# A change to a kernel

A Trainium2 kernel in raw Bass for eight cores. Each change is traced through the code before it is run; then its result is given, and at the end why.

## The inputs

From the reference program:

~~~python
D_MODEL = 1024
BATCH = 16
SEQ = 2048
DEPTH = 4
D_FF = 2816
FFN_RES_WEIGHT = 0.5
CONV_A_CH = 512
CONV_A_WIDTH = 31
CONV_B_CH = 512
CONV_B_WIDTH = 3
NSA_HEADS = 16
NSA_KV_GROUPS = 1
NSA_HEADS_PER_GROUP = NSA_HEADS // NSA_KV_GROUPS
HEAD_DIM = 64
CMP_BLOCK = 32
CMP_STRIDE = 16
CMP_HIDDEN = 128
SLC_BLOCK = 64
SLC_TOPK = 16
WINDOW = 512
Q_BLOCK = 128
POOL_WINDOWS = (2, 4, 8, 16)
POOL_GROUP_CH = 64
POOL_CH = len(POOL_WINDOWS) * POOL_GROUP_CH
REL_BUCKETS = 32
REL_MAX_DIST = 128
DN_ALPHA = (2 * DEPTH) ** 0.25
DN_BETA = (8 * DEPTH) ** -0.25
N_EVEN = (DEPTH + 1) // 2
N_ODD = DEPTH // 2
EVEN_IN = 2 * CONV_A_CH + 3 * CONV_B_CH
EVEN_OUT = CONV_A_CH + CONV_B_CH
NSA_Q = NSA_HEADS * HEAD_DIM
KV_W = NSA_KV_GROUPS * HEAD_DIM
NSA_GATES = 3 * NSA_HEADS
ODD_IN = NSA_Q + 6 * KV_W + NSA_GATES + POOL_CH
ODD_OUT = NSA_Q + POOL_CH
NEG_INF = -1e30
FORCE = 1e30
kernel_name = 'hybrid_conv_nsa_pool_macaron'
def setup_inputs(seed: int = 0) -> dict:
    key = jax.random.key(seed)
    keys = iter(jax.random.split(key, 40))
    def nrm(shape, scale):
        return jax.random.normal(next(keys), shape, jnp.float32) * scale
    D = D_MODEL
    return {
        'x': nrm((BATCH, SEQ, D), 1.0),
        'c': nrm((BATCH, D), 1.0),
        'ada_w': nrm((DEPTH, D, 9 * D), 0.2 * D ** -0.5),
        'ada_b': nrm((DEPTH, 9 * D), 0.02),
        'ln_g': 1.0 + nrm((DEPTH, 3, D), 0.02),
        'ln_b': nrm((DEPTH, 3, D), 0.02),
        'ffn_w_gate': nrm((DEPTH, 2, D, D_FF), D ** -0.5),
        'ffn_w_up': nrm((DEPTH, 2, D, D_FF), D ** -0.5),
        'ffn_w_down': nrm((DEPTH, 2, D_FF, D), DN_BETA * D_FF ** -0.5),
        'ev_w_in': nrm((N_EVEN, D, EVEN_IN), D ** -0.5),
        'ev_conv_a_w': nrm((N_EVEN, CONV_A_WIDTH, CONV_A_CH), CONV_A_WIDTH ** -0.5),
        'ev_conv_a_b': nrm((N_EVEN, CONV_A_CH), 0.02),
        'ev_norm_a_g': 1.0 + nrm((N_EVEN, CONV_A_CH), 0.02),
        'ev_norm_a_b': nrm((N_EVEN, CONV_A_CH), 0.02),
        'ev_conv_b_w': nrm((N_EVEN, CONV_B_WIDTH, CONV_B_CH), CONV_B_WIDTH ** -0.5),
        'ev_w_out': nrm((N_EVEN, EVEN_OUT, D), DN_BETA * EVEN_OUT ** -0.5),
        'od_w_in': nrm((N_ODD, D, ODD_IN), D ** -0.5),
        'od_cmp_pe_k': nrm((N_ODD, CMP_BLOCK, HEAD_DIM), 0.1),
        'od_cmp_pe_v': nrm((N_ODD, CMP_BLOCK, HEAD_DIM), 0.1),
        'od_cmp_w1_k': nrm((N_ODD, CMP_BLOCK * HEAD_DIM, CMP_HIDDEN), (CMP_BLOCK * HEAD_DIM) ** -0.5),
        'od_cmp_w2_k': nrm((N_ODD, CMP_HIDDEN, HEAD_DIM), CMP_HIDDEN ** -0.5),
        'od_cmp_w1_v': nrm((N_ODD, CMP_BLOCK * HEAD_DIM, CMP_HIDDEN), (CMP_BLOCK * HEAD_DIM) ** -0.5),
        'od_cmp_w2_v': nrm((N_ODD, CMP_HIDDEN, HEAD_DIM), CMP_HIDDEN ** -0.5),
        'od_pool_w': nrm((N_ODD, len(POOL_WINDOWS), POOL_GROUP_CH, POOL_GROUP_CH), POOL_GROUP_CH ** -0.5),
        'od_pool_scale': 1.0 + nrm((N_ODD, POOL_CH), 0.1),
        'od_w_out': nrm((N_ODD, ODD_OUT, D), DN_BETA * ODD_OUT ** -0.5),
        'rel_bias': nrm((REL_BUCKETS, NSA_HEADS), 0.5),
    }
~~~

## The kernel

This version passes the check below. Parts that the changes do not touch are left out, as marked.

~~~python
import heapq
import math
import numpy as np
import concourse.bass as bass
import concourse.mybir as mybir
from concourse.bass_utils import run_bass_kernel_spmd
F32 = mybir.dt.float32
BF16 = mybir.dt.bfloat16
AF = mybir.ActivationFunctionType
ALU = mybir.AluOpType
AX = mybir.AxisListType
D = 1024
S = 2048
NT = S // 128
DFF = 2816
NJ = DFF // 128
DEPTH = 4
NST = 3 * DEPTH
# ... lines 19 to 40 left out
        self.eng, self.fns, self.dur, self.prio, self.preds, self.nbytes = eng, fns, dur, prio, preds, nbytes
        self.cost = 1.0
class Prog:
# ... lines 44 to 52 left out
        self.ops = []
# ... lines 54 to 57 left out
        self.psum = nc.alloc_psum_tensor("psum", [128, 4096], F32)
    def _handle(self, space, name, shape, dt, off):
        key = (space, off, tuple(shape), str(dt))
# ... lines 61 to 70 left out
    def tile(self, name, shape, dt, off, space="sb"):
        n = int(np.prod(shape[1:])) * (2 if dt == BF16 else 4)
        h = self._handle(space, name, shape, dt, off)
        lo, hi = off, off + n
        deps, keep = set(), []
        for t in self.live[space]:
            segs, hit = [], False
            for a, b in t.segs:
                if a < hi and lo < b:
                    hit = True
                    if a < lo:
                        segs.append((a, lo))
                    if hi < b:
                        segs.append((hi, b))
                else:
                    segs.append((a, b))
            if hit:
                deps |= t.frontier()
                t.segs = segs
                t.dead = True
            if t.segs:
                keep.append(t)
        t = Tile(h, deps, [(lo, hi)])
        keep.append(t)
        self.live[space] = keep
        return t
# ... lines 97 to 101 left out
    def op(self, eng, dur, fns, r=(), w=(), prio=None, after=(), nbytes=0):
# ... lines 103 to 143 left out
    def dma(self, q, out, in_, nbytes, r=(), w=(), prio=None, after=(), transpose=False, cost=1.0, **kw):
        if transpose:
            f = lambda e: e.dma_start_transpose(out=out, in_=in_)
        else:
            f = lambda e: e.dma_start(out=out, in_=in_, **kw)
        i = self.op(q, 4.1e-6 * nbytes if transpose else 0.0, f, r, w, prio, after, nbytes)
        self.ops[i].cost = cost
        return i
# ... lines 152 to 161 left out
    def schedule(self):
        ops = self.ops
# ... lines 164 to 179 left out
        while True:
# ... lines 181 to 193 left out
            while f and f[0][0] <= best:
                _, i = heapq.heappop(f)
                heapq.heappush(rd, (ops[i].prio, i))
            _, i = heapq.heappop(rd)
# ... lines 198 to 220 left out
    def emit(self):
        nc, ops = self.nc, self.ops
        E = {"pe": nc.tensor, "act": nc.scalar, "dve": nc.vector, "pool": nc.gpsimd, "sp": nc.sync}
        sems, idx = [], {}
        for e in ("pe", "act", "dve", "pool"):
            idx[e] = len(sems)
            sems.append(nc.alloc_semaphore("s_" + e))
        base = {}
        for q, n in self.NSLOT.items():
            base[q] = len(sems)
            for j in range(n):
                sems.append(nc.alloc_semaphore("d_%s%d" % (q, j)))
# ... lines 233 to 235 left out
        last = [None] * n
# ... lines 237 to 239 left out
        for i in self.order:
            o = ops[i]
            e, eng = o.eng, E[o.eng]
# ... lines 243 to 261 left out
            for _, p in need:
                q = ops[p]
                if sn[q.slot] < q.cnt:
                    waits.append((q.slot, q.cnt))
                    np.maximum(sn, q.vc, out=sn)
            for s, c in waits[:0:-1]:
                eng.wait_ge(sems[s], c)
# ... lines 269 to 296 left out
class Ring:
    def __init__(self, P, name, shape, dt, off, n, space="sb"):
        self.P, self.name, self.shape, self.dt, self.n, self.space = P, name, shape, dt, n, space
        size = int(np.prod(shape[1:])) * (2 if dt == BF16 else 4)
        size = (size + 31) // 32 * 32
        self.offs = [off + i * size for i in range(n)] if not isinstance(off, (list, tuple)) else list(off)
        self.n = len(self.offs)
        self.i = 0
    def next(self):
        o = self.offs[self.i]
# ... lines 307 to 312 stand in the diff
            [(1, 0, 0), (1, 0, 1), (1, 2, 0), (1, 2, 1)]]
for _p in range(1, 6):
    for _k in (1, 0, 2):
        MODBANKS.append([(2 * _p + q // 2, _k, q % 2) for q in range(4)])
class Build:
    def __init__(self, stages=NST):
        self.nstages = stages
        nc = self.nc = bass.Bass("TRN2", target_bir_lowering=False)
        self.P = Prog(nc)
        self.inputs()
        self.common()
        self.gate = ()
        self.prologue()
        self.marks = []
        for s in range(stages):
            l, sub = divmod(s, 3)
# ... lines 329 to 338 left out
        return self.nc.dram_tensor(name, list(shape), F32, kind="ExternalInput").ap()
    def dint(self, name, shape, dt=F32):
        return self.P.dram(self.nc.dram_tensor(name, list(shape), dt, kind="Internal").ap())
    def mm(self, mms, r, w, dur=None, prio=None, after=(), part=0):
        if part and len(mms) > part:
            for i in range(0, len(mms), part):
                m = mms[i:i + part]
                self.mm(m, r, w, dur and dur * len(m) / len(mms), prio, after)
            return self.lastpe
        fns = []
        tot = 0.0
        for (o, l, rh, st, sp) in mms:
            fns.append(lambda e, o=o, l=l, rh=rh, st=st, sp=sp: e.matmul(o, l, rh, start=st, stop=sp, skip_group_check=True))
        if dur is None:
            n = 1
            for d in mms[0][2].shape[1:]:
                n *= d
            dur = len(mms) * max((n + 5) / 2400.0, 0.025)
        self.lastpe = self.P.op("pe", dur, fns, r, w, prio, after)
        return self.lastpe
# ... lines 359 to 365 left out
    def tt(self, out, in0, in1, op, r, w, n, eng="dve", rate=None, prio=None):
        rate = rate or (1.06e-3 if eng == "dve" else 2.2e-3)
        return self.P.op(eng, 0.15 + n * rate, lambda e: e.tensor_tensor(out=out, in0=in0, in1=in1, op=op), r, w, prio)
    def ts(self, out, in0, s1, s2, op0, op1, r, w, n, eng="dve", rate=1.06e-3, prio=None):
        if op1 is None:
            f = lambda e: e.tensor_scalar(out=out, in0=in0, scalar1=s1, scalar2=None, op0=op0)
        else:
            f = lambda e: e.tensor_scalar(out=out, in0=in0, scalar1=s1, scalar2=s2, op0=op0, op1=op1)
        return self.P.op(eng, 0.15 + n * rate, f, r, w, prio)
    def stt(self, out, in0, sc, in1, op0, op1, r, w, n, eng="dve", prio=None):
        return self.P.op(eng, 0.16 + n * 1.09e-3 + (1.1e-3 * n if eng == "pool" else 0), lambda e: e.scalar_tensor_tensor(out=out, in0=in0, scalar=sc, in1=in1, op0=op0, op1=op1), r, w, prio)
    def cp(self, out, in_, r, w, n, eng="dve", rate=1.1e-3, prio=None):
        if eng == "act":
            return self.P.op("act", 0.172 + n * 0.833e-3, lambda e: e.copy(out=out, in_=in_), r, w, prio)
        return self.P.op(eng, 0.15 + n * rate, lambda e: e.tensor_copy(out=out, in_=in_), r, w, prio)
    def ms(self, ap, val, w, eng="pool", n=64):
        return self.P.op(eng, 0.1 + n * 1e-3, lambda e: e.memset(ap, val), (), w)
    def bank(self, b, n=1):
        return self.P.tile("ps", (128, 512 * n), F32, b * 2048, "ps")
    def inputs(self):
        d = self.din
        self.x_d = d("x", (2, S, D))
# ... lines 388 to 392 left out
        self.wgu_d = d("wgu", (8, NJ, 128, 2048))
# ... lines 394 to 418 left out
        self.tabM_t = nc.dram_tensor("tabM", [16, 128, 384], BF16, kind="Internal")
        self.tabM = self.P.dram(self.tabM_t.ap())
        self.out = self.P.dram(nc.dram_tensor("out", [2, S, D], F32, kind="ExternalOutput").ap())
# ... lines 422 to 428 stand in the diff
        o = BASE + 161792
        self.xin = Ring(P, "xin", (128, D), F32, o, 3); o += 3 * 4096
        self.zr = Ring(P, "z", (128, D), F32, o, 3); o += 3 * 4096
        self.hbr = Ring(P, "hb", (128, D), BF16, o, 2); o += 2 * 2048
        self.vo = {}
        for n in ("G", "A1", "A0", "lg", "lb"):
            self.vo[n] = o
# ... lines 436 to 440 left out
        self.smtop = o
# ... lines 442 to 461 stand in the diff
        return c
    def mod_g(self, bank, psb):
        ps = psb()
        yield from self.mod_mms(bank, ps)
        c = self.mod_load(bank)
        self.tt(c[:, 0:512], ps[:, 0:512], c[:, 0:512], ALU.add, [ps, c], [c], 512)
# ... lines 468 to 493 stand in the diff
        P.dma("sp", x[0:33, 0:16], self.rbx_d[:, :], 2112, w=[(x, 0)])
        P.dma("sp", x[0:33, 16:400], self.ohp_d[:, :], 50688, w=[(x, 1)])
        for h8 in range(2):
            r = self.xin.next()
            rb = r[0:33, :].rearrange("p (h n) -> p h n", h=8)
            self.cp(rb, x[0:33, h8 * 8:h8 * 8 + 8].unsqueeze(2).to_broadcast([33, 8, 128]), [x], [r], 1024)
            for h in range(0, 8, 2):
                t = self.hbr.next()
                for i in range(2):
                    ps = psb()
                    self.mm([(ps[:, 0:384], rb[:, h + i, :], x[0:33, 16:400], True, True)], [r, x], [ps], dur=0.7)
                    self.cp(t[:, i * 384:(i + 1) * 384], ps[:, 0:384], [ps], [(t, i)], 384, "act")
                h0 = h8 * 8 + h
                P.dma("sp", self.tabM[h0:h0 + 2].rearrange("h p n -> p h n"), t[:, 0:768].rearrange("p (h n) -> p h n", h=2), 128 * 1536,
                      r=[t], w=[(self.tabM, h0)])
        yield
    def prologue(self):
        P = self.P
        cT = self.P.tile("cT", (128, 8, 2), F32, BASE + 59392)
        zpad = P.tile("zpad", (128, 4, 32), BF16, BASE + 59392 + 64)
        P.dma("sp", cT[:], self.cT_d.rearrange("(k p) b -> p k b", p=128), 8192, w=[cT])
        self.ms(self.condT[:], 0.0, [self.condT], "dve")
        self.act(self.condT[:, :, 0:2], cT[:], AF.Silu, [cT], [self.condT], 16)
        self.ms(zpad[:], 0.0, [zpad], "pool", 128)
# ... lines 518 to 545 stand in the diff
            t = self.P.tile("v" + n, (128, D), F32, self.vo[n])
            self.P.dma("sp", t[:], self.vecd[s, ty, b:b + 1, :].to_broadcast([128, D]), 128 * 4096,
                       r=[(self.vecd, (s, ty, 0)), (self.vecd, (s, ty, 1))], w=[t])
            v[n] = t
        return v
    def wo_load(self, s, b, wo, src, n):
        g = self.vecs(s, b, ("G",), (0,))["G"]
        for c in range(n):
# ... lines 554 to 567 stand in the diff
        P = self.P
        gt = b * NT + t
        rows = slice(t * 128, (t + 1) * 128)
        x = self.xin.next()
        src = self.x_d[b, rows, :] if s == 0 else self.xs[b, rows, :]
        P.dma("sp", x[:], src, 128 * 4096, r=[(self.xs, gt)], w=[x])
        z = self.zr.next()
        sm = self.sm.next()
        acc = (lambda k: dict(accum_out=sm[:, k:k + 1])) if norm == "act" else (lambda k: {})
        for h in range(2):
            hs = slice(h * 512, (h + 1) * 512)
# ... lines 579 to 590 left out
        if norm == "act":
# ... lines 592 to 596 left out
            self.tt(sm[:, 2:3], sm[:, 6:7], sm[:, 5:6], ALU.subtract, [(sm, 5), (sm, 6)], [(sm, 1)], 1)
# ... lines 598 to 601 left out
            P.op("dve", 0.2, lambda e: e.bn_aggr(out=sm[:, 0:2], in_=st[:].rearrange("p (a c) -> p a c", a=2)), [st], [(sm, 0)])
            P.op("dve", 0.15, lambda e: e.tensor_scalar_add(out=sm[:, 2:3], in0=sm[:, 1:2], scalar1=EPS), [(sm, 0)], [(sm, 1)])
# ... lines 604 to 614 stand in the diff
                self.stt(hb[:, h], z[:, h], rs, v["A0"][:, h], ALU.mult, ALU.add, [(z, i), (sm, 2), v["A0"]], [(hb, i)], D // parts)
            P.dma("sp", self.hs[(s + 1) % 2][b, rows, :], hb[:], 128 * 2048, r=[hb], w=[(self.hs[(s + 1) % 2], gt)])
        for i, h in enumerate(hf):
            self.stt(x[:, h], x[:, h], rs, v["lb"][:, h], ALU.mult, ALU.add, [(x, i), (sm, 2), v["lb"]], [(x, i)], D // parts)
        if last:
# ... lines 620 to 627 stand in the diff
        P = self.P
        fi = 2 * l + f
# ... lines 630 to 642 stand in the diff
        NA = 18
        wd = None
        for blk in range(4):
            b = blk // 2
            if blk % 2 == 0:
# ... lines 648 to 659 stand in the diff
                if k not in ats:
                    ats[k] = P.tile("act", (128, {0: 12, 12: NA - 12, NA: NJ - NA}[k], 1024), BF16, ACT_O + k * 2048)
                return ats[k], j - k
# ... lines 663 to 670 stand in the diff
                for u in range(2):
                    for q in range(2):
# ... lines 673 to 679 stand in the diff
                    sg = sgr.next()
                    self.act(sg[:], pss[0, q][:], AF.Silu, [pss[0, q]], [sg], 512)
                    self.tt(ta[:, ja, q * 512:(q + 1) * 512], sg[:], pss[1, q][:], ALU.mult, [sg, pss[1, q]], [(ta, (ja, q))], 512)
                if blk == 0 and j in (6, 9, 12, 15):
                    if wd is None:
                        wd = P.tile("wd", (128, NJ, D), BF16, WD_O)
                    c0 = (j - 6) * 2
                    c1 = min(NJ, c0 + 6)
                    P.dma("pool", wd[:, c0:c1, :], self.w_down[l, f, c0 * 128:c1 * 128, :].rearrange("(c p) d -> p c d", p=128),
# ... lines 689 to 702 stand in the diff
                if j >= 1:
                    while mods and next(mods[0], 1) == 1:
                        mods.pop(0)
            for mg in mods:
# ... lines 707 to 713 stand in the diff
                    for c0 in range(0, NJ, 6):
                        c1 = min(NJ, c0 + 6)
                        self.mm([(y[:], at(j)[0][:, at(j)[1], t * 128:(t + 1) * 128], wd[:, j, h * 512:(h + 1) * 512], j == 0, j == NJ - 1) for j in range(c0, c1)],
                                [(at(j)[0], (at(j)[1], t // 4)) for j in range(c0, c1)] + [(wd, c0)], [y])
                    return y
                self.ln_tail(s, b, t0 + t, yfn, v)
    def wcast(self, fi, j):
        if fi < 8 and j < NJ:
            wb = self.wb[fi % 2]
            self.P.dma("pool", wb[j], self.wgu_d[fi, j], 128 * 8192, w=[(wb, j)], after=self.gate)
    def even(self, s, jl):
        P = self.P
        P.boost = 0
        o = BASE
        hTr = Ring(P, "hTe", (128, 8, 512), BF16, o, 2); o += 16384
# ... lines 729 to 766 left out
        for gg in (1, 0, 3, 4, 2):
# ... lines 768 to 774 left out
        for g8 in range(8):
# ... lines 776 to 780 left out
            hT = hTr.next()
# ... lines 782 to 785 left out
            for c in range(4):
                th = Cc = M = CB = None
                for gg in (1, 0, 3, 4, 2):
                    ps = pr.next()
# ... lines 790 to 797 stand in the diff
                    elif gg == 0:
                        self.stt(U[:, c, :], th[:], 1.0, ps[:], ALU.add, ALU.mult, [th, ps], [(U, c)], 512)
                    elif gg == 3:
                        Cc = Ccr.next()
                        self.cp(Cc[:], ps[:], [ps], [Cc], 512, "act")
                    elif gg == 4:
# ... lines 804 to 818 left out
            for sh in range(4):
                c0 = g * 512 + 4 - sh
# ... lines 821 to 844 left out
            for x in range(2):
                pb = yb.next()
# ... lines 847 to 857 left out
            for t in range(4):
                tc = slice(t * 128, (t + 1) * 128)
                def yfn(h):
                    y = yb.next()
                    hs = slice(h * 512, (h + 1) * 512)
# ... lines 863 to 868 left out
    def odd(self, s, jl):
        P = self.P
        win = self.od_w_in[jl]
        o = BASE
# ... lines 873 to 879 stand in the diff
        bP = P.tile("biasP", (128, 4, 4, 128), BF16, o); o += 4096
        bD = P.tile("biasD", (128, 4, 4, 128), BF16, o); o += 4096
        assert o <= BASE + 59392
# ... lines 883 to 888 left out
        c1 = P.tile("c1", (128, 4), F32, o); o += 32
# ... lines 890 to 895 left out
        wg = P.tile("wg", (128, 8, 48), BF16, o); o += 768
# ... lines 897 to 920 left out
        for _ in range(2):
            ks2.append(P.tile("ksT", (128, S), BF16, o)); o += 4096
            kw2.append(P.tile("kwT", (128, S), BF16, o)); o += 4096
            vs2.append(P.tile("vsw", (128, NT, 2, 65), BF16, o)); o += 4160
# ... lines 925 to 927 left out
        for _ in range(2):
            kc2.append([P.tile("kcT", (128, 128), BF16, o + i * 256) for i in range(2)]); o += 512
            vc2.append(P.tile("vcx", (128, 97), BF16, o)); o += 224
# ... lines 931 to 936 left out
        misc1 = Ring(P, "po", (128, 512), F32, [2048 * i for i in (6, 7)], 2, "ps")
        misc4 = Ring(P, "po", (128, 512), F32, [2048 * i for i in (4, 5, 6, 7)], 4, "ps")
        Sr = Ring(P, "pS", (128, 1024), F32, [0, 4096], 2, "ps")
        pvr = Ring(P, "pv", (128, 512), F32, [8192, 10240], 2, "ps")
        col = lambda c0, n: win[:, c0:c0 + n].rearrange("(k p) n -> p k n", p=128)
        for (d0, c0, n) in ((0, 1024, 128), (128, 1152, 64), (192, 1280, 64)):
            P.dma("pool", wA[:, :, d0:d0 + n], col(c0, n), 1024 * n * 4, w=[(wA, d0)])
        for (d0, c0) in ((0, 1216), (64, 1344)):
            P.dma("pool", wV[:, :, d0:d0 + 64], col(c0, 64), 1024 * 256, w=[(wV, d0)])
        P.dma("pool", wu[:], col(1456, 256), 1 << 20, w=[wu])
        def loads1():
# ... lines 948 to 958 left out
            for b in range(2):
                self.ms(uh2[b][:, :, 0, :], 0.0, [(uh2[b], -1)], "dve", 32)
            self.ms(shb[64:96, :], 0.0, [shb], "dve", 64)
            P.dma("pool", shb[64:81, :], self.shiftbig_d[:, :], 16864, w=[shb])
            P.dma("pool", idb[:], self.ident_d[:, :], 65536, w=[idb])
            for b in range(2):
                for i in range(2):
                    self.ms(kc2[b][i][:], 0.0, [(kc2[b][i], 0), (kc2[b][i], 1)], "dve", 40)
# ... lines 967 to 978 stand in the diff
            for b in range(2):
                self.ms(vs2[b][:, :, :, 64:65], 1.0, [(vs2[b], -1)], "pool", 32)
                self.ms(ks2[b][64:96, :], 0.0, [(ks2[b], "x0")], "pool", 2048)
                self.ms(kw2[b][64:128, :], 0.0, [(kw2[b], "x0")], "pool", 2048)
                P.dma("pool", ks2[b][96:128, :], self.bi_d[:, :], 262144, w=[(ks2[b], "x1")])
            self.ms(wbd[:], 0.0, [wbd], "dve", 256)
            for gi in range(4):
                hh, cc = gi % 2, gi // 2
                P.dma("pool", wbd[hh * 64:(hh + 1) * 64, cc, hh * 64:(hh + 1) * 64], self.od_pool_w[jl, gi], 16384, r=[], w=[wbd])
            P.dma("sp", psc[:], self.od_pool_scale[jl], 1024, w=[psc])
            P.dma("sp", cor[:], self.corrw_d[:, :, :], 16384, w=[cor])
        def loads3():
# ... lines 991 to 994 left out
            P.dma("sp", bb[:], self.bbig_d[:, :], 32768, w=[bb], after=g)
            P.dma("sp", idf[:], self.ident_d[:, :], 65536, w=[idf], after=g)
        def w1_piece(i, ring):
            w = ring.next()
            P.dma("pool", w[:], self.od_w1[jl, :, i * 8:(i + 1) * 8, :], 128 * 4096, w=[w])
            return w
        state = {}
# ... lines 1002 to 1008 stand in the diff
            gs = slice(g * 512, (g + 1) * 512)
            for ch in range(2):
                ps = ring.next()
                self.mm([(ps[:], wA[:, k, ch * 128:(ch + 1) * 128], hT[:, k, :], k == 0, k == 7) for k in range(8)], [wA, hT], [ps], part=2)
                if ch == 0:
                    self.cp(kvc[:, gs], ps[:], [ps], [(kvc, g)], 512, prio=len(P.ops) - 600)
# ... lines 1015 to 1018 left out
            for t in range(4):
                self.mm([(ps[:, t * 128:(t + 1) * 128], hT[:, k, t * 128:(t + 1) * 128], wV[:, k, :], k == 0, k == 7) for k in range(8)],
                        [wV, hT], [(ps, t)], dur=8 * 0.06, part=4)
            self.cp(vs[:, g * 4:g * 4 + 4, :, 0:64], ps[:].rearrange("p (t a d) -> p t a d", t=4, a=2), [ps, (vs, -1)], [(vs, g)], 512, prio=len(P.ops) - 600)
            uh = uh2[b]
            ps = ring.next()
            for c in range(2):
                self.mm([(ps[:, c * 32:(c + 1) * 32], wu[:, k, c * 128:(c + 1) * 128], hT[:, k, :].rearrange("p (a t) -> p a t", a=2)[:, :, 240:256], k == 0, k == 7)
                         for k in range(8)], [wu, hT], [(ps, c)], dur=8 * 0.025)
            self.cp(uh[:, :, 2 * g + 1:2 * g + 3, :], ps[:, 0:64].rearrange("p (c a t) -> p c a t", c=2, a=2), [ps], [(uh, g)], 64, prio=len(P.ops) - 600)
# ... lines 1029 to 1036 stand in the diff
                pa, pb = p0[:, 0:128], p1[:, 0:128]
                pr_ = [p0, p1]
            pp = (pa, pb)
            wring = w1r if b else Ring(P, "w1", (128, 8, 128), BF16, list(w1r.offs) + [w1o, w1o + 2048], 4)
            for i in range(4):
                w = w1_piece(i, wring)
                for j in range(2):
                    ms = []
                    for l8 in range(4 * j, 4 * j + 4):
                        l = i * 8 + l8
                        for r in range(2):
                            R = slice(r * 64, (r + 1) * 64)
                            ms.append((pp[r][:, 0:127], w[R, l8, :], kvc[R, l:l + 2017:16], l == 0, l == 31))
                    if b == 0:
                        for l8 in range(4 * j, 4 * j + 4):
                            l = i * 8 + l8
                            for r in range(2):
                                R = slice(r * 64, (r + 1) * 64)
                                ms.append((pp[r][:, 127:128], w[R, l8, :], peT[R, l:l + 1], False, l == 31))
                    self.mm(ms, [w, kvc, peT], pr_, dur=4 * 0.06)
            for r in range(2):
                if b == 0:
                    self.cp(c1[:, r:r + 1], pp[r][:, 127:128], pr_, [(c1, r)], 1)
                xh, th, hd = xhr.next(), thr.next(), hid.next()
                self.ts(xh[:, 0:127], pp[r][:, 0:127], c1[:, r:r + 1], None, ALU.add, None, pr_ + [(c1, r)], [xh], 127)
                self.act(th[:, 0:127], xh[:, 0:127], AF.Tanh, [xh], [th], 127, scale=0.5)
                self.stt(hd[:, 0:127], th[:, 0:127], 1.0, xh[:, 0:127], ALU.add, ALU.mult, [th, xh], [hd], 127)
                po = ring.next()
                if r == 0:
                    self.mm([(po[0:64, 0:127], w2k[:], hd[:, 0:127], True, True)], [w2k, hd], [po])
                    for x in kc:
                        self.ts(x[0:64, 0:127], po[0:64, 0:127], 0.5, None, ALU.mult, None, [po], [(x, 0)], 127)
                else:
                    self.mm([(po[0:127, 0:64], hd[:, 0:127], w2v[:], True, True)], [w2v, hd], [po])
                    self.ts(vc[0:127, 0:64], po[0:127, 0:64], 0.5, None, ALU.mult, None, [po], [(vc, 0)], 64)
        def qgroup(b, gr, slot, ring):
            if ("hT", b, gr // 2) not in state:
                hT = hTr.next()
                self.load_hT(s, b, gr // 2 * 4, 4, hT[:], hT)
                state["hT", b, gr // 2] = hT
            hT = state["hT", b, gr // 2]
            c0 = (gr % 2) * 256
            cs = slice(c0, c0 + 256)
            q = qt[slot]
            if gr < 4 and slot in dirty:
                dirty.remove(slot)
                self.ms(q[96:128], 0.0, [(q, 0), (q, 1), (q, "s0"), (q, "s1")], "dve", 1100)
# ... lines 1084 to 1091 stand in the diff
                        self.act(qo, qi, AF.Copy, [ps], [(q, c // 4)], 512, scale=0.125, prio=len(P.ops) - 600)
                    else:
                        self.ts(qo, qi, 0.125, None, ALU.mult, None, [ps], [(q, c // 4)], 512, prio=len(P.ops) - 600)
            ps = ring.next()
# ... lines 1096 to 1148 left out
        def evac_fn(b, Q, st, v, need_q):
            AHEAD = 600
            def evac(br, qb, hg, po, pv):
                half, par = divmod(hg, 2)
                hs = slice(4 * half, 4 * half + 4)
# ... lines 1154 to 1159 left out
                pb = len(P.ops) - AHEAD
# ... lines 1161 to 1195 left out
                def yfn(h):
                    yh = misc1.next()
                    hs = slice(h * 512, (h + 1) * 512)
                    for c0 in range(0, 10, 2):
                        self.mm([(yh[:], y[:, c, qs] if c < 2 else oc[:, c - 2, :], wo[:, (c + 8) % 10, hs], c == 0, c == 9) for c in range(c0, c0 + 2)],
                                [y, oc, wo], [yh])
                    return yh
                self.ln_tail(s, b, qb, yfn, v, "dve", 600, 2, True)
# ... lines 1204 to 1209 stand in the diff
        def attention(b, v):
            ks, kw, vs, kc, vc = ks2[b], kw2[b], vs2[b], kc2[b], vc2[b]
# ... lines 1212 to 1236 left out
            LOOK, AHEAD = 2, 600
            def begin(qb):
                st[qb] = dict(acc=self.zr.next(), ih=ihr.next() if qb >= 8 else None)
            def emit_S(si):
# ... lines 1241 to 1247 left out
                ms = []
                for p, (hg, kb, first, last) in enumerate(parts):
                    half, par = divmod(hg, 2)
                    hs = slice(4 * half, 4 * half + 4)
# ... lines 1252 to 1282 left out
            for si, (br, qb, parts) in enumerate(steps):
# ... lines 1284 to 1291 left out
                for p, (hg, kb, first, last) in enumerate(parts):
# ... lines 1293 to 1298 left out
                    self.mm([(pv[:, i, :], pt[:, p * 512 + i * 128:p * 512 + (i + 1) * 128], vap, first and i == 0, last and i == 3)
                             for i in range(4)], [pt] + vr, [po], dur=4 * (nv + 5) / 2400.0, prio=len(P.ops) - AHEAD)
                    if last:
                        evac(br, qb, hg, po, pv)
        for g in (1, 2, 3, 0):
# ... lines 1304 to 1318 stand in the diff
    large = 16 + (np.log(nf / np.float32(16)) / np.float32(math.log(128 / 16)) * np.float32(16)).astype(np.int32)
    return np.where(n < 16, n, np.minimum(large, 31))
def struct_consts():
# ... lines 1322 to 1336 left out
    jl = np.arange(128)[:, None]
# ... lines 1338 to 1348 left out
        for sp in range(64):
# ... lines 1350 to 1375 left out
def make_in_maps(inputs, ncores=8):
# ... lines 1377 to 1383 left out
    for bank, chunks in enumerate(MODBANKS):
        for q, (s, kind, hf) in enumerate(chunks):
            l, sub = divmod(s, 3)
# ... lines 1387 to 1407 left out
    col = lambda a: f(a).reshape(2, 4, 128).transpose(0, 2, 1)
# ... lines 1409 to 1437 left out
~~~

## The check

Each version is built for the chip and then run in the instruction-level simulator with its race detector on. The run must end, and the outputs must be finite and agree with the reference within bounds. A version can fail by a data race, a semaphore race, a deadlock, NaN or inf, wrong values, a read of memory that it has not written, or a refusal by the build. The simulator fills memory that was never written with NaN and refuses most reads of bytes that still belong to an earlier tile. The race detector takes semaphore waits and drains, with what follows from them, as order. Queue order serves between TensorE's matmuls and transposes, except in the row-tile case below; on another engine it does not order a compute instruction's write after an earlier compute instruction's read, whatever the distance. It also counts as data races, when nothing orders them, two engines on one PSUM bank and 32-partition quadrant, reads included; two matmuls from different row tiles of one tiling mode into one bank and quadrant; and two Pool instructions in which different Q7 cores both read or both write the same 16 partitions, the cores being counted from each operand's start partition. A wait on an engine's compute instruction covers its earlier compute instructions. Most reads of SBUF or PSUM bytes last written under another tensor's name are refused, padding included.

## Change 1, to the kernel above

~~~diff
--- before.py
+++ after.py
@@ -307,6 +307,7 @@
         self.i = (self.i + 1) % self.n
         return self.P.tile(self.name, self.shape, self.dt, o, self.space)
 BASE = 16512
+ACT_O, WD_O = BASE + 59392, BASE + 59392 + 45056
 TOP = 229344
 MODBANKS = [[(0, 0, 0), (0, 0, 1), (0, 1, 0), (0, 1, 1)],
             [(1, 1, 0), (1, 1, 1), (0, 2, 0), (0, 2, 1)],
@@ -422,7 +423,7 @@
         self.xs = self.dint("xs", (2, S, D))
         self.hs = [self.dint("hs%d" % i, (2, S, D), BF16) for i in range(2)]
         self.wb = [self.dint("wb%d" % i, (NJ, 128, 2048), BF16) for i in range(2)]
-        self.vecd = self.dint("vecd", (NST, 3, 2, D))
+        self.vecd = self.dint("vecd", (NST, 5, 2, D))
         self.ustk = self.dint("ustk", (2, 512, 32 + S), BF16)
     def common(self):
         P = self.P
@@ -442,20 +443,20 @@
         assert o <= TOP, o
         self.ms(self.mh[:, 0:1], -0.5, [self.mh], "dve")
         self.wa = Ring(P, "wa", (128, 4, 512), BF16, BASE + 149504, 3)
-    def mod_mms(self, bank, ps):
+    def mod_mms(self, bank, ps, ring=None):
         for k in range(8):
-            wa = self.wa.next()
+            wa = (ring or self.wa).next()
             self.P.dma("pool", wa[:], self.ada_p[bank, k].rearrange("p (q n) -> p q n", q=4), 128 * 8192, w=[wa], after=self.gate)
             self.mm([(ps[q * 32:(q + 1) * 32, :], self.condT[:, k, :], wa[:, q, :], k == 0, k == 7) for q in range(4)],
                     [wa, self.condT], [ps], dur=0.26)
             yield
-    def vec_store(self, t, c0, bank, kinds):
+    def vec_store(self, t, c0, bank, kinds, ty=None):
         for q, (s, kind, hf) in enumerate(MODBANKS[bank]):
             if s >= NST or kind not in kinds:
                 continue
-            ty = (2, 1, 0)[kind]
-            self.P.dma("sp", self.vecd[s, ty, :, hf * 512:(hf + 1) * 512], t[q * 32:q * 32 + 2, c0:c0 + 512], 4096,
-                       r=[t], w=[(self.vecd, (s, ty, hf))])
+            y = (2, 1, 0)[kind] if ty is None else ty
+            self.P.dma("sp", self.vecd[s, y, :, hf * 512:(hf + 1) * 512], t[q * 32:q * 32 + 2, c0:c0 + 512], 4096,
+                       r=[t], w=[(self.vecd, (s, y, hf))])
     def mod_load(self, bank):
         c = self.xin.next()
         self.P.dma("sp", c[:], self.modc[bank], 128 * 4096, w=[c])
@@ -468,26 +469,43 @@
         self.stt(c[:, 0:512], c[:, 0:512], 1.0, c[:, 512:1024], ALU.add, ALU.mult, [c], [c], 512)
         self.vec_store(c, 0, bank, (2,))
         yield
-    def mod_sc(self, bank, psb, mixed=False):
-        n = 64 if mixed else 128
-        z = self.zr.next()
+    def mod_scale(self, bank, psb, z, mixed=False):
         ps = psb()
         yield from self.mod_mms(bank, ps)
         c = self.mod_load(bank)
         self.tt(z[:, 0:512], ps[:, 0:512], c[:, 0:512], ALU.add, [ps, c], [z], 512)
-        self.stt(c[:, 512:1024], z[:, 0:512], 1.0, c[:, 512:1024], ALU.add, ALU.mult, [z, c], [c], 512)
+        self.ts(z[:, 0:512], z[:, 0:512], 1.0, None, ALU.add, None, [z], [z], 512)
+        self.tt(c[:, 512:1024], z[:, 0:512], c[:, 512:1024], ALU.mult, [z, c], [c], 512)
         self.vec_store(c, 512, bank, (1, 2))
+        if mixed:
+            self.vec_store(z, 0, bank, (1,), 3)
         yield
+    def mod_shift(self, bank, psb, z, mixed=False):
+        n = 64 if mixed else 128
         ps = psb()
-        yield from self.mod_mms(bank + 1, ps)
-        c = self.mod_load(bank + 1)
+        yield from self.mod_mms(bank, ps)
+        c = self.mod_load(bank)
         self.tt(z[:, 512:1024], ps[:, 0:512], c[:, 0:512], ALU.add, [ps, c], [z], 512)
-        self.stt(c[0:n, 512:1024], z[0:n, 0:512], 1.0, c[0:n, 512:1024], ALU.add, ALU.mult, [z, c], [c], 512)
+        if mixed:
+            self.vec_store(z, 512, bank, (0,), 4)
+        self.tt(c[0:n, 512:1024], z[0:n, 0:512], c[0:n, 512:1024], ALU.mult, [z, c], [c], 512)
         self.tt(c[0:n, 512:1024], z[0:n, 512:1024], c[0:n, 512:1024], ALU.add, [z, c], [c], 512)
         if mixed:
             self.stt(c[64:128, 512:1024], z[64:128, 512:1024], 1.0, c[64:128, 512:1024], ALU.add, ALU.mult, [z, c], [c], 512)
-        self.vec_store(c, 512, bank + 1, (0, 2))
+        self.vec_store(c, 512, bank, (0, 2))
         yield
+    def mod_sc(self, bank, psb):
+        z = self.zr.next()
+        yield from self.mod_scale(bank, psb, z)
+        yield from self.mod_shift(bank + 1, psb, z)
+    def mod_first(self, psb):
+        yield from self.mod_scale(1, psb, self.zr.next(), True)
+    def mod_second(self, psb):
+        z = self.zr.next()
+        self.ms(z[:, 0:512], 0.0, [z], "dve", 512)
+        for hf in range(2):
+            self.P.dma("sp", z[hf * 32:hf * 32 + 2, 0:512], self.vecd[1, 3, :, hf * 512:(hf + 1) * 512], 4096, r=[(self.vecd, (1, 3, hf))], w=[z])
+        yield from self.mod_shift(2, psb, z, True)
     def tables(self, psb):
         P = self.P
         x = self.xin.next()
@@ -518,28 +536,36 @@
         for b in range(2):
             P.dma("sp", self.ustk[b, :, 0:32].rearrange("(c p) t -> p c t", p=128), zpad[:], 32768, r=[zpad], w=[(self.ustk, (b, -1))])
         ps = self.bank(4)
-        for _ in self.mod_mms(0, ps):
-            pass
+        marks = []
+        for _ in self.mod_mms(0, ps, Ring(P, "wa0", (128, 4, 512), BF16, WD_O, 8)):
+            marks.append(self.lastpe)
+        self.gate = (marks[3],)
+        self.late = (marks[5],)
         c = self.mod_load(0)
         self.tt(c[:, 0:512], ps[:, 0:512], c[:, 0:512], ALU.add, [ps, c], [c], 512)
         self.tt(c[:, 0:512], c[:, 0:512], c[:, 512:1024], ALU.add, [c], [c], 512)
         self.vec_store(c, 0, 0, (0, 1))
-    def init_vecs(self, b, offs):
+    def init_vecs(self, s, b, types, offs):
         v = {}
-        for n, ty, o in zip(("A1", "A0"), (1, 2), offs):
+        for n, ty, o in zip(("A1", "A0"), types, offs):
             t = self.P.tile("i" + n, (128, D), F32, o)
-            self.P.dma("sp", t[:], self.vecd[0, ty, b:b + 1, :].to_broadcast([128, D]), 128 * 4096,
-                       r=[(self.vecd, (0, ty, 0)), (self.vecd, (0, ty, 1))], w=[t], after=self.gate)
+            self.P.dma("sp", t[:], self.vecd[s, ty, b:b + 1, :].to_broadcast([128, D]), 128 * 4096,
+                       r=[(self.vecd, (s, ty, 0)), (self.vecd, (s, ty, 1))], w=[t], after=self.gate)
             v[n] = t
         return v
-    def init_h(self, b, t, v):
+    def init_h(self, s, b, t, v, xr=None, hr=None, eng="dve"):
         P = self.P
-        x = self.xin.next()
-        P.dma("sp", x[:], self.x_d[b, t * 128:(t + 1) * 128, :], 128 * 4096, w=[x], after=self.gate)
-        hb = self.hbr.next()
-        self.tt(x[:], x[:], v["A1"][:], ALU.mult, [x, v["A1"]], [x], 1024)
-        self.tt(hb[:], x[:], v["A0"][:], ALU.add, [x, v["A0"]], [hb], 1024)
-        P.dma("sp", self.hs[0][b, t * 128:(t + 1) * 128, :], hb[:], 128 * 2048, r=[hb], w=[(self.hs[0], b * NT + t)])
+        x = (xr or self.xin).next()
+        g = b * NT + t
+        rows = slice(t * 128, (t + 1) * 128)
+        if s == 0:
+            P.dma("sp", x[:], self.x_d[b, rows, :], 128 * 4096, w=[x], after=self.gate)
+        else:
+            P.dma("sp", x[:], self.xs[b, rows, :], 128 * 4096, r=[(self.xs, g)], w=[x], after=self.gate)
+        hb = (hr or self.hbr).next()
+        self.tt(x[:], x[:], v["A1"][:], ALU.mult, [x, v["A1"]], [x], 1024, eng)
+        self.tt(hb[:], x[:], v["A0"][:], ALU.add, [x, v["A0"]], [hb], 1024, eng)
+        P.dma("sp", self.hs[s][b, rows, :], hb[:], 128 * 2048, r=[hb], w=[(self.hs[s], g)])
     def vecs(self, s, b, names, types):
         v = {}
         for n, ty in zip(names, types):
@@ -554,14 +580,14 @@
             x = self.xin.next()
             self.P.dma("sp", x[:], src[c * 128:(c + 1) * 128, :], 128 * 4096, w=[x])
             self.tt(wo[:, c, :], x[:], g[:], ALU.mult, [x, g], [(wo, c)], 1024, "pool")
-    def ln_vecs(self, s, b, gate=True):
+    def ln_vecs(self, s, b, gate=True, nxt=True):
         v = self.vecs(s, b, ("G",), (0,)) if gate else {}
-        if s + 1 < self.nstages:
+        if s + 1 < self.nstages and nxt:
             v.update(self.vecs(s + 1, b, ("A1", "A0"), (1, 2)))
         l, sub = divmod(s, 3)
         for n, src in (("lg", self.ln_g), ("lb", self.ln_b)):
             t = self.P.tile("v" + n, (128, D), F32, self.vo[n])
-            self.P.dma("sp", t[:], src[l, sub:sub + 1, :].to_broadcast([128, D]), 128 * 4096, w=[t])
+            self.P.dma("sp", t[:], src[l, sub:sub + 1, :].to_broadcast([128, D]), 128 * 4096, w=[t], after=self.gate if s == 0 else ())
             v[n] = t
         return v
     def ln_tail(self, s, b, t, yfn, v, norm="act", ahead=60, parts=1, folded=False):
@@ -604,11 +630,12 @@
         P.op("pool", 0.6, lambda e: e.tensor_tensor(out=sm[:, 3:4], in0=sm[:, 2:3], in1=self.mh[:, 0:1], op=ALU.pow), [(sm, 1), self.mh], [(sm, 2)])
         mu, rs = sm[:, 0:1], sm[:, 3:4]
         last = s == self.nstages - 1
-        hb = None if last else self.hbr.next()
+        noh = last or "A1" not in v
+        hb = None if noh else self.hbr.next()
         hf = [slice(i * D // parts, (i + 1) * D // parts) for i in range(parts)]
         for i, h in enumerate(hf):
             self.stt(x[:, h], z[:, h], mu, v["lg"][:, h], ALU.subtract, ALU.mult, [z, (sm, 0), v["lg"]], [(x, i)], D // parts)
-        if not last:
+        if not noh:
             for i, h in enumerate(hf):
                 self.stt(z[:, h], z[:, h], mu, v["A1"][:, h], ALU.subtract, ALU.mult, [z, (sm, 0), v["A1"]], [(z, i)], D // parts)
             for i, h in enumerate(hf):
@@ -620,8 +647,12 @@
             P.dma("sp", self.out[b, rows, :], x[:], 128 * 4096, r=[x], w=[(self.out, gt)])
         else:
             P.dma("sp", self.xs[b, rows, :], x[:], 128 * 4096, r=[x], w=[(self.xs, gt)])
-    def load_hT(self, s, b, t0, n, dst, key=None):
+    def load_hT(self, s, b, t0, n, dst, key=None, step=None):
         H = self.hs[s % 2]
+        if step:
+            for i in range(0, n, step):
+                self.load_hT(s, b, t0 + i, step, dst[:, :, i * 128:(i + step) * 128], (key[0], (key[1], i)))
+            return
         self.P.dma("sp", dst, H[b, t0 * 128:(t0 + n) * 128, :], n * 128 * 2048,
                    r=[(H, b * NT + t) for t in range(t0, t0 + n)], w=[key], transpose=True)
     def ffn(self, s, l, f):
@@ -630,13 +661,12 @@
         hTr = Ring(P, "hT", (128, 8, 1024), BF16, BASE, 2)
         wgr = Ring(P, "wgu", (128, 2, 8, 128), BF16, BASE + 32768, 5)
         sgr = Ring(P, "sg", (128, 512), F32, BASE + 53248, 3)
-        ACT_O, WD_O = BASE + 59392, BASE + 59392 + 45056
         gub = Ring(P, "gu", (128, 512), F32, [0, 2048, 4096, 6144], 4, "ps")
         yb = Ring(P, "y", (128, 512), F32, [8192 + 2048 * i for i in range(4)], 4, "ps")
         wb = self.wb[fi % 2]
         yn = lambda: yb.next()
-        plan = {0: [[self.mod_sc(1, yn, True)], [self.tables(yn)], [self.mod_sc(3, yn)], []],
-                2: [[self.mod_g(5, yn)], [self.mod_sc(6, yn)], [self.mod_g(8, yn)], []],
+        plan = {0: [[self.mod_first(yn)], [], [self.mod_second(yn)], [self.mod_sc(3, yn)]],
+                2: [[self.mod_g(5, yn)], [self.mod_sc(6, yn)], [self.mod_g(8, yn)], [self.tables(yn)]],
                 3: [[], [self.mod_sc(9, yn)], [self.mod_g(11, yn)], []],
                 5: [[], [self.mod_sc(12, yn)], [self.mod_g(14, yn)], []],
                 6: [[], [self.mod_sc(15, yn)], [self.mod_g(17, yn)], []]}.get(s, [[], [], [], []])
@@ -648,12 +678,16 @@
                 v = None
             t0 = (blk % 2) * 8
             if s == 0 and blk == 0:
-                v0 = self.init_vecs(0, (self.vo["A1"], self.vo["A0"]))
+                v0 = self.init_vecs(0, 0, (1, 2), (self.vo["A1"], self.vo["A0"]))
+                xr = Ring(P, "x0", (128, D), F32, ACT_O + 24576, 5)
+                hr = Ring(P, "h0", (128, D), BF16, WD_O + 32768, 4)
                 for t in range(8):
-                    self.init_h(0, t, v0)
+                    self.init_h(0, 0, t, v0, xr, hr, "pool" if t % 4 == 1 else "dve")
             hT = hTr.next()
             for q in range(2):
-                self.load_hT(s, b, t0 + 4 * q, 4, hT[:, :, q * 512:(q + 1) * 512], (hT, q))
+                self.load_hT(s, b, t0 + 4 * q, 4, hT[:, :, q * 512:(q + 1) * 512], (hT, q), 1 if s + blk == 0 else 4)
+                if s + blk + q == 0:
+                    late = [self.late] * 2 + [(len(P.ops) - 1,)] * 3
             ats = {}
             def at(j):
                 k = 0 if j < 12 else 12 if j < NA else NA
@@ -663,8 +697,11 @@
             mods = list(plan[blk])
             for j in range(NJ):
                 wg = wgr.next()
-                if s == 0:
-                    P.dma("pool", wg[:], self.wgu_d[fi, j].rearrange("p (u k n) -> p u k n", u=2, k=8), 128 * 8192, w=[wg])
+                if s == 0 or fi == 1 and blk == 0 and j >= 12:
+                    P.dma("pool", wg[:], self.wgu_d[fi, j].rearrange("p (u k n) -> p u k n", u=2, k=8), 128 * 8192, w=[wg],
+                          after=late[j] if s + blk == 0 and j < 5 else ())
+                    if fi:
+                        P.dma("sp", wb[j].rearrange("p (u k n) -> p u k n", u=2, k=8), wg[:], 128 * 4096, r=[wg], w=[(wb, j)])
                 else:
                     P.dma("sp", wg[:], wb[j].rearrange("p (u k n) -> p u k n", u=2, k=8), 128 * 4096, r=[(wb, j)], w=[wg])
                 pss = {}
@@ -673,7 +710,7 @@
                         ps = gub.next()
                         pss[u, q] = ps
                         i = self.mm([(ps[:], wg[:, u, k, :], hT[:, k, q * 512:(q + 1) * 512], k == 0, k == 7) for k in range(8)],
-                                    [wg, (hT, q)], [ps])
+                                    [wg] + [(hT, (q, x)) for x in ((0, 1, 2, 3) if s + blk == 0 else (0,))], [ps])
                 self.gate = (i,)
                 ta, ja = at(j)
                 for q in range(2):
@@ -689,14 +726,18 @@
                           (c1 - c0) * 128 * 4096, w=[(wd, c0)], after=self.gate)
                 if s == 0:
                     if blk == 0 and 8 <= j < 16:
-                        self.init_h(0, j, v0)
+                        self.init_h(0, 0, j, v0)
                     if blk == 1 and j < 16:
                         if j == 0:
-                            v0 = self.init_vecs(1, (ACT_O + NA * 2048, ACT_O + NA * 2048 + 4096))
-                        self.init_h(1, j, v0)
-                    if blk >= 2 and j % 4 == 0:
+                            v0 = self.init_vecs(0, 1, (1, 2), (ACT_O + NA * 2048, ACT_O + NA * 2048 + 4096))
+                        self.init_h(0, 1, j, v0)
+                    if blk == 3 and j < 16 and self.nstages > 1:
+                        if j == 0:
+                            v0 = self.init_vecs(1, 0, (3, 4), (ACT_O + NA * 2048, ACT_O + NA * 2048 + 4096))
+                        self.init_h(1, 0, j, v0)
+                    if blk >= 2 and j % 4 == 1:
                         self.wcast(1, (blk - 2) * 6 + j // 4)
-                elif blk >= 1 and j % 3 == 0 and (s + 1) % 3 != 1:
+                elif blk >= 1 and j % 3 == 0 and ((s + 1) % 3 != 1 or s == 6):
                     self.wcast(fi + 1, (blk - 1) * 8 + j // 3)
                 elif blk >= 2 and j % 4 == 0:
                     self.wcast(fi + 1, (blk - 2) * 6 + j // 4)
@@ -707,7 +748,7 @@
                 for _ in mg:
                     pass
             if v is None:
-                v = self.ln_vecs(s, b)
+                v = self.ln_vecs(s, b, nxt=s + b > 0)
             for t in range(8):
                 def yfn(h):
                     y = yb.next()
@@ -790,8 +831,6 @@
                     n0 = gg * 512 + c * 128
                     i = self.mm([(ps[:], win[:, k, n0:n0 + 128], hT[:, k, :], k == 0, k == 7) for k in range(8)], [(win, gg), hT], [ps])
                     self.gate = (i,)
-                    if gg == 1 and g8 >= 1 and c in (0, 2):
-                        self.wcast(4 * jl + 1, 12 + (g8 - 1) * 2 + c // 2)
                     if gg == 1:
                         th = thr.next()
                         self.act(th[:], ps[:], AF.Tanh, [ps], [th], 512, scale=0.5)
@@ -873,7 +912,8 @@
         wA = P.tile("wA", (128, 8, 256), BF16, o); o += 4096
         wV = P.tile("wV", (128, 8, 128), BF16, o); o += 2048
         hTr = Ring(P, "hTo", (128, 8, 512), BF16, o, 2); o += 16384
-        wq = P.tile("wq", (128, 8, 1024), BF16, o); o += 16384
+        hT0 = Ring(P, "hTq", (128, 8, 512), BF16, o, 2)
+        wqo = o; o += 16384
         wu = P.tile("wu", (128, 8, 256), BF16, o); o += 4096
         w1r = Ring(P, "w1", (128, 8, 128), BF16, o, 2); o += 4096
         kvc = P.tile("kvcT", (128, S), BF16, o); o += 4096
@@ -967,12 +1007,14 @@
                 self.ms(vc2[b][:, 0:64], 0.0, [(vc2[b], 0)], "pool", 97)
                 self.ms(vc2[b][:, 64:65], 1.0, [(vc2[b], 0)], "pool", 1)
                 P.dma("pool", vc2[b][:, 65:97], self.ov_d[:, :], 16384, w=[(vc2[b], 0)])
-            P.dma("pool", wq[:], col(0, 1024), 1 << 22, w=[wq])
             for t, off in ((bD, 127), (bP, 255)):
                 for hg in range(4):
                     h0 = 8 * (hg // 2) + (hg % 2)
                     P.dma("sp", t[:, hg, :, :], self.skew(off + h0 * 49152, 383, 128), 262144 * 2, r=[self.tabM], w=[(t, hg)])
         def loads2():
+            wq = state["wq"] = P.tile("wq", (128, 8, 1024), BF16, wqo)
+            for c in range(0, 1024, 256):
+                P.dma("pool", wq[:, :, c:c + 256], col(c, 256), 1 << 20, w=[(wq, c)])
             P.dma("pool", wg[:], col(1408, 48), 196608, w=[wg])
             self.cp(qt[1][64:96], qt[0][64:96], [(qt[0], "x")], [(qt[1], "x")], 4096, rate=0.3e-3)
             self.ms(qt[1][96:128], 0.0, [(qt[1], "s0"), (qt[1], "s1")], "dve", 1100)
@@ -1002,7 +1044,7 @@
         dirty = set()
         def kv(b, g, ring):
             ks, kw, vs = ks2[b], kw2[b], vs2[b]
-            hT = hTr.next()
+            hT = (hT0 if b == 0 and g in (1, 2) else hTr).next()
             self.load_hT(s, b, g * 4, 4, hT[:], hT)
             if g == 0:
                 state["hT", b, g] = hT
@@ -1029,8 +1071,8 @@
         def compress(b, ring):
             kc, vc = kc2[b], vc2[b]
             if ring is misc1:
-                ph = Sr.next()
-                pa, pb = ph[:, 0:128], ph[:, 512:640]
+                ph = ring.next()
+                pa, pb = ph[:, 0:128], ph[:, 256:384]
                 pr_ = [ph]
             else:
                 p0, p1 = ring.next(), ring.next()
@@ -1084,8 +1126,8 @@
             for c in range(0, 8, 2):
                 ps = ring.next()
                 for c2 in range(2):
-                    self.mm([(ps[:, c2 * 256:(c2 + 1) * 256], wq[:, k, (c + c2) * 128:(c + c2 + 1) * 128], hT[:, k, cs], k == 0, k == 7) for k in range(8)],
-                            [wq, hT], [(ps, c2)], part=4)
+                    self.mm([(ps[:, c2 * 256:(c2 + 1) * 256], state["wq"][:, k, (c + c2) * 128:(c + c2 + 1) * 128], hT[:, k, cs], k == 0, k == 7) for k in range(8)],
+                            [(state["wq"], c // 2 * 256), hT], [(ps, c2)], part=4)
                 for r in range(2):
                     qo, qi = q[0:64, r, c:c + 2, :], ps[r * 64:(r + 1) * 64].rearrange("p (c n) -> p c n", c=2)
                     if r == 0:
@@ -1204,6 +1246,8 @@
                 if b == 0 and qb < 10:
                     self.gate = (self.lastpe,)
                     self.wcast(4 * jl + 3, 12 + qb)
+                if b == 0 and qb == 14:
+                    compress(1, misc1)
                 if b == 0 and qb in (7, 9, 11, 13):
                     kv(1, {7: 1, 9: 2, 11: 3, 13: 0}[qb], misc1)
             return evac
@@ -1304,15 +1348,14 @@
             kv(0, g, misc4)
             if g == 1:
                 loads1()
-        loads2()
+            if g == 2:
+                loads2()
         compress(0, misc4)
         for b in range(2):
             if b:
                 self.wo_load(s, 1, wo, self.od_w_out[jl], 10)
             v = self.ln_vecs(s, b, False)
             attention(b, v)
-            if b == 0:
-                compress(1, misc1)
 def t5_bucket_np(dist):
     n = np.maximum(dist, 0)
     nf = np.maximum(n, 1).astype(np.float32)
~~~

### Trace

1. Hunks in order.
 - `ACT_O, WD_O` become module constants; `vecd` grows from 3 to 5 types.
 - `mod_mms` takes a ring; `vec_store` takes a type.
 - `mod_sc` splits into `mod_scale` and `mod_shift`; `mod_first` and `mod_second` are new.
 - The prologue uses ring `wa0` (8 slots at WD_O) and sets `gate` and `late`.
 - `init_vecs` and `init_h` take a stage, rings and an engine.
 - `ln_vecs` gets `nxt`; `ln_tail` gets `noh`; `load_hT` gets `step`.
 - `ffn`: new plan, rings `x0` and `h0`, direct weight loads for fi 1 from j 12, new `wcast` points. `even` loses a `wcast`.
 - `odd`: ring `hTq` shares the bytes of `wq`, and `wq` moves into `loads2`.
 - `compress` takes one `misc1` bank in place of a two-bank `pS` tile, and for b=1 it is called at qb 14.

2. Modulation. Does type 3 or 4 get read before it is written? `mod_first` runs bank 1 in blk 0: chunks (1,1,0), (1,1,1), (0,2,0), (0,2,1). `self.vec_store(z, 0, bank, (1,), 3)` stores 1+scale of stage 1, both halves, from rows 0 and 32. `mod_second` in blk 2 clears all of z[:, 0:512], then loads rows 0:2 and 32:34 from `vecd[1, 3]` with keys (1,3,0) and (1,3,1). Bank 2 holds (1,0,0), (1,0,1), (1,2,0), (1,2,1), so the rows match. Type 4 is stored there, and `init_vecs(1, 0, (3, 4), ...)` is traced in blk 3, later. Rows 64:128 use the gate formula and read only z[:, 512:1024], which the `tt` wrote. Each read has its writer.

3. Stage 1 vectors. `ln_vecs(s, b, nxt=s + b > 0)` skips A1 and A0 for s=0, b=0, so `noh` is true and `hs[1]` for batch 0 is not written in the tail. Who writes it? In blk 3, `self.init_h(1, 0, j, v0)` for j 0..15 reads `xs` with key g and writes `hs[1]` rows 0..15. For b=1 the tail has A1 from types 1 and 2, stored in blks 0 and 2 before that `ln_vecs`. All 32 tiles are covered, and xs·(1+scale)+shift is the same modulation of the normalised row.

4. Space. `wa0` takes 8·4096 = 32768 from WD_O; `h0` takes 4·2048 from WD_O+32768 and ends at 40960, under the 45056 of `wd`. `x0` takes 5·4096 = 20480 from ACT_O+24576 and ends at 45056, exactly WD_O. `cT` and `zpad` sit at ACT_O, below `x0`. The init vectors at ACT_O+36864 fill 8192 bytes, which is the j≥18 segment of 4·2048; that segment is first named at j=18, after j=15. `tile()` collects the frontier of overlapped tiles, so the claims are ordered.

5. hT keys. With step 1, `load_hT` writes keys (q, 0) to (q, 3) with destinations of 128 columns each; the matmul reads `(hT, (q, x))` for all four. With step 4 the only key is (q, 0), read by `(0,)`. `late` has five entries and is indexed for j<5; it is set at q=0, before the j loop.

6. Weights. For fi=1, s=0 casts j at j%4==1 (1, 5, ..., 21), six each in blks 2 and 3, giving 0..11. Stage 2 blk 0 loads 12..21 directly and stores `wb[j]` with its key; blk 1 reads them. For fi=5 the `even` casts are gone, but `s == 6` now takes the every-third rule: eight per block over blks 1..3 gives 24, covering 22. No weight is missing.

7. Tables. `tables` moves to stage 2 blk 3; `tabM` is first read in stage 4 with `r=[self.tabM]`. The move closes on that.

8. wq against hTq. Two slots of 8·512·2 = 8192 give 16384, the size of `wq`. Order of kv is g = 1, 2, 3, 0; g 1 and 2 take `hT0`, and `loads2` names `wq` after g=2. Slots g=3 and g=0 use `hTr`, so `state["hT", 0, 0]` stays alive for `qgroup`. The four column pieces have keys 0, 256, 512, 768, and c//2·256 for c = 0, 2, 4, 6 gives the same keys.

9. `compress(1, misc1)`. Its inputs: kv(1, 0) is traced at qb 13, so `kvc` is whole at qb 14, and `c1` was written at b=0. Now the banks: `ph = ring.next()` is a (128, 512) F32 tile, one 2 KiB bank (6 or 7), and `pa, pb = ph[:, 0:128], ph[:, 256:384]`. Both accumulators are in one bank. Before, 0:128 and 512:640 of the 1024-wide tile lay in two banks. For b=0, `p0, p1` are still separate banks.

10. Is sharing one bank legal here? The loop appends `(pp[r][:, 0:127], w[R, l8, :], kvc[R, l:l + 2017:16], l == 0, l == 31)` with R = 0:64 for r=0 and 64:128 for r=1. The contraction is 64 rows, from start partition 0, then 64: two row tiles of one tiling mode. Each output covers 128 partitions, so all four quadrants of the same bank. First trip: l=0, r=0 then r=1; middle: l=16, both; last: l=31, both. Adjacent TensorE instructions carry no wait inside one op. The Trainium skill's PSUM page says that different row tiles must not access one bank at once and that software must synchronise them; it measures error 1004 or silently wrong sums. The check excludes queue order across row tiles. This pair is therefore a conflict on every schedule.

11. Values from the same lines. At l=0, r=0 sets start and writes columns 0:127; then r=1 with start clears the bits of the whole bank in all quadrants. At l=1, r=0 without start finds its bits clear and overwrites, losing the l=0 term of the key path. The PSUM page states this as wrong numbers with no error. The output error would be one term of 32 in batch 1's compressed keys, visible only at the final comparison.

12. Weighing. Steps 2 to 8 close on printed lines. The row-tile conflict of step 9 and 10 is certain and is met while the simulator runs; the lost term is judged only against the outputs afterwards. The forecast is a data race in PSUM in `compress(1, misc1)`, between the r=0 and r=1 matmuls, with wrong values behind it.

Verdict before the run: it fails with a data race (chance of passing: 4 in 100).

### Result

The version failed with a data race.

~~~text
PsumBankConflict: PSUM bank conflict (core 0): PE WRITE(psum) and the earlier PE WRITE(psum) both use PSUM bank 6, partitions 0-31, and nothing orders them: the earlier instruction is PE instruction #22255 and engine PE is only synchronized with PE instructions through #22222. PSUM collision: two Tensor Engine matmuls from different row tiles (stationary operands at SBUF partitions 0 and 64, tiling mode 64x128) write the same PSUM bank quadrant (partitions 0-127 and 0-127) without ordering. The PE array runs different row tiles of one tiling mode concurrently; on trn2 this is NRT error 1004 (PSUM_COLLISION) at 4 or more fp32 columns per matmul and silently wrong sums at 1-2 columns.
Prior Instruction I-31054 :  PE Matmult wait:S[s_dve]>=3390 out=[dt.float32@psum_set+3072:[[4096, 128], [1, 127]]] in=[dt.bfloat16@kvcT_100_134_set:[[2048, 64], [16, 127]], dt.bfloat16@w1_139_173_set:[[1024, 64], [1, 128]]] start_tensor_calc=True stop_tensor_calc=False tile_size=(64, 128) tile_position=(0, 0) 
Current Instruction I-31055 :  PE Matmult out=[dt.float32@psum_set+3328:[[4096, 128], [1, 127]]] in=[dt.bfloat16@kvcT_100_134_set+131072:[[2048, 64], [16, 127]], dt.bfloat16@w1_139_173_set+65536:[[1024, 64], [1, 128]]] start_tensor_calc=True stop_tensor_calc=False tile_size=(64, 128) tile_position=(64, 0) 
~~~

## Trying a fix

Step 10 found this fault. I-31054 (tile_position (0, 0)) writes psum offset 3072, bank 6; I-31055 (tile_position (64, 0)) writes 3328, 256 columns on. They are r=0 and r=1; PE #22255 lies beyond #22222. Two banks are needed, plus reads naming only each `r`'s bank, since `po` reclaims `p0`.

~~~diff
--- before.py
+++ after.py
@@ -1071,12 +1071,7 @@
         def compress(b, ring):
             kc, vc = kc2[b], vc2[b]
-            if ring is misc1:
-                ph = ring.next()
-                pa, pb = ph[:, 0:128], ph[:, 256:384]
-                pr_ = [ph]
-            else:
-                p0, p1 = ring.next(), ring.next()
-                pa, pb = p0[:, 0:128], p1[:, 0:128]
-                pr_ = [p0, p1]
+            p0, p1 = ring.next(), ring.next()
+            pa, pb = p0[:, 0:128], p1[:, 0:128]
+            pr_ = [p0, p1]
             pp = (pa, pb)
             wring = w1r if b else Ring(P, "w1", (128, 8, 128), BF16, list(w1r.offs) + [w1o, w1o + 2048], 4)
@@ -1099,7 +1094,7 @@
             for r in range(2):
                 if b == 0:
-                    self.cp(c1[:, r:r + 1], pp[r][:, 127:128], pr_, [(c1, r)], 1)
+                    self.cp(c1[:, r:r + 1], pp[r][:, 127:128], [pr_[r]], [(c1, r)], 1)
                 xh, th, hd = xhr.next(), thr.next(), hid.next()
-                self.ts(xh[:, 0:127], pp[r][:, 0:127], c1[:, r:r + 1], None, ALU.add, None, pr_ + [(c1, r)], [xh], 127)
+                self.ts(xh[:, 0:127], pp[r][:, 0:127], c1[:, r:r + 1], None, ALU.add, None, [pr_[r], (c1, r)], [xh], 127)
                 self.act(th[:, 0:127], xh[:, 0:127], AF.Tanh, [xh], [th], 127, scale=0.5)
                 self.stt(hd[:, 0:127], th[:, 0:127], 1.0, xh[:, 0:127], ALU.add, ALU.mult, [th, xh], [hd], 127)
~~~

The two accumulators take banks 6 and 7, so neither the row tiles nor the start bits meet. For r=0 `po` reclaims bank 6 after `xh` has read it; for r=1 bank 7 likewise. `kv(1, ...)` already cycles both `misc1` slots at this place, so likely no tile is held there. With four slots b=0 keeps its banks. The remaining risk is a later fault that the first one hid, in left-out attention lines or the final values. Chance of passing: 85 in 100.

The patched version passed the check.

The run confirms that separate banks cure the race; the version was not run on a chip. `compress(1, misc1)` stays at qb 14 but gives up its one-bank form, occupying both `misc1` slots. The narrower reads (`[pr_[r]]`) were not tested alone: that they "are needed" is a guess at the left-out lines of `op`, as is that no tile is held there ("likely"). The printed lines show no second place to mend.

## Why change 1 failed

The deciding rule is on the Trainium skill's PSUM page: matmuls of different row tiles of one tiling mode must not write one bank and quadrant unordered, and for the check queue order does not serve there. In the earlier passing kernel, columns 0:128 and 512:640 of a two-bank `pS` tile protected this loop. A chip would be harmed: the page measured error 1004 at 4 or more fp32 columns, and each matmul here has 127.

The trace in hindsight. Steps 9 and 10 decide the case and hold: step 9 gives the bank arithmetic, step 10 the row tiles. The lost term of step 11 was never reached: the failing run stopped at I-31055, the very start that would clear the other sum's written bits, before the r=0 matmul at l=1 that would overwrite. The loss follows from the PSUM rule, and the patched version lacks it because each sum has its own bank. The failing run stopped at this pair and left steps 2 to 8 open; the patched version keeps those parts of the change and passed.

To carry over. When a change moves two interleaved matmul accumulations into one PSUM tile, check the stationary operands' start partitions, the tiling mode and each output's bank and quadrants: different row tiles of one tiling mode must not write one bank and quadrant without ordering, and a second start in the bank clears the first sum's written bits in the quadrants it writes.
